# A change to a kernel

A Trainium2 kernel in Tile. Each change is traced through the code before it is run; then its result is given, and at the end why.

## The inputs

From the reference program:

~~~python
D_MODEL = 1024
BATCH = 1
SEQ = 512
DEPTH = 1
SB_HEADS = 8
SB_HEAD_DIM = 64
SB_WIDTH = SB_HEADS * SB_HEAD_DIM
SB_BLOCK = 128
GDN_HEADS = 4
GDN_HEAD_DIM = 128
GDN_WIDTH = GDN_HEADS * GDN_HEAD_DIM
GDN_CHUNK = 64
CONV_K = 4
EPS = 1e-6
SPLIT_SIZES = (3 * SB_WIDTH, SB_WIDTH, 3 * GDN_WIDTH, GDN_WIDTH, GDN_HEADS, GDN_HEADS, D_MODEL, D_MODEL)
N_IN = 3 * SB_WIDTH + SB_WIDTH + 3 * GDN_WIDTH + GDN_WIDTH + 2 * GDN_HEADS + 2 * D_MODEL
DIFF_HEADS = 4
DIFF_HEAD_DIM = 64
DIFF_WIDTH = DIFF_HEADS * 2 * DIFF_HEAD_DIM
FOX_HEADS = 8
FOX_HEAD_DIM = 64
FOX_WIDTH = FOX_HEADS * FOX_HEAD_DIM
MIX_WIDTH = DIFF_WIDTH + FOX_WIDTH
IN_COLS = 3 * DIFF_WIDTH + 3 * FOX_WIDTH + FOX_HEADS
D_FF = 4 * D_MODEL
N_BUCKETS = 32
MAX_DISTANCE = 128
Q_BLOCK = 128
NEG = -1e30
_drawn_inputs = setup_inputs
def setup_inputs(seed=0):
    out = dict(first_inputs(seed))
    for name, value in second_inputs(seed + 1).items():
        if name != "x":
            out[name + "_2"] = value
    return out
def setup_inputs(seed=0):
    import zlib
    import numpy as np
    out = dict(_drawn_inputs(seed))
    spreads = {}
    factors = {'b_f_2': 39.216, 'lam_q1_2': 26.158, 'lam_k1_2': 2.782, 'lam_q2_2': 8.0, 'lam_k2_2': 8.0}
    for name, (base, spread) in spreads.items():
        noise = np.random.default_rng([zlib.crc32(name.encode()), seed]).standard_normal(out[name].shape)
        drawn = base * np.exp(spread * noise) if base else spread * noise
        out[name] = __import__('jax').numpy.asarray(drawn.astype(out[name].dtype))
    for name, factor in factors.items():
        out[name] = (out[name] * factor).astype(out[name].dtype)
    return out
~~~

## The kernel

This version passes the check below. Parts that the changes do not touch are left out, as marked.

~~~python
import math
from contextlib import ExitStack
import concourse.bass as bass
import concourse.tile as tile
from concourse import mybir
from concourse._compat import with_exitstack
F32 = mybir.dt.float32
F32R = mybir.dt.float32r
AF = mybir.ActivationFunctionType
ALU = mybir.AluOpType
P = 128
S = 512
D = 1024
NT = S // P
KD = D // P
EPS = 1e-6
NEG = -1e30
HB = 8
HD = 64
HG = 4
HF = 4
N_BUCKETS = 32
MAX_DISTANCE = 128
LAMBDA_INIT = 0.8 - 0.6 * math.exp(0.0)
GD = 128
class Net:
    def __init__(self, ctx, tc, a, out):
        self.ctx, self.tc, self.nc, self.a, self.out = ctx, tc, tc.nc, a, out
        self.n = 0
        self.banks = {}
    def nm(self, s):
        self.n += 1
        return f"{s}_{self.n}"
    def t(self, pool, shape, dt, tag, bufs=1):
        return pool.tile(list(shape), dt, tag=tag, bufs=bufs, name=self.nm(tag))
    def tmp(self, tag, n=S, dt=F32):
        return self.t(self.tp, [P, n], dt, tag, self.bufs.get(tag, 1))
    def small(self, n, tag="sm", bufs=16):
        return self.t(self.tp, [P, n], F32, tag, bufs)
    def bank(self, tag):
        pool, n = self.banks[tag]
        return self.t(pool, [P, S], F32, tag, n)
    def psum(self, ctx, **banks):
        pool = ctx.enter_context(
            self.tc.tile_pool(name=self.nm("ps"), bufs=1, space=bass.MemoryType.PSUM)
        )
        self.banks.update({tag: (pool, n) for tag, n in banks.items()})
    def consts(self):
        nc, a = self.nc, self.a
        cp = self.cp
        c = lambda n, shape, dt=F32: cp.tile(list(shape), dt, tag=n, name=n)
        self.ones = c("ones", [P, P])
        nc.gpsimd.memset(self.ones, 1.0)
        self.ident = c("ident", [P, P])
        nc.gpsimd.affine_select(
            out=self.ident, in_=self.ones, pattern=[[-1, P]], compare_op=ALU.is_equal,
            fill=0.0, base=0, channel_multiplier=1,
        )
        self.le = c("le", [P, P])
        nc.gpsimd.affine_select(
            out=self.le, in_=self.ones, pattern=[[1, P]], compare_op=ALU.is_ge,
            fill=0.0, base=0, channel_multiplier=-1,
        )
        self.gt = c("gt", [P, P])
        nc.gpsimd.affine_select(
            out=self.gt, in_=self.ones, pattern=[[-1, P]], compare_op=ALU.is_gt,
            fill=0.0, base=0, channel_multiplier=1,
        )
        self.ones_r = c("ones_r", [P, P], F32R)
        nc.vector.tensor_copy(self.ones_r, self.ones)
        self.nones_r = c("nones_r", [P, P], F32R)
        nc.vector.tensor_scalar(self.nones_r, self.ones, -1.0, None, ALU.mult)
        self.ntri_r = c("ntri_r", [P, P], F32R)
        tr = c("tr", [P, P])
        nc.vector.tensor_add(tr, self.gt, self.ident)
        nc.vector.tensor_scalar(self.ntri_r, tr, -1.0, None, ALU.mult)
        self.eps = c("eps", [P, 1])
        nc.gpsimd.memset(self.eps, EPS)
        self.lnqs = c("lnqs", [P, 1])
        nc.gpsimd.memset(self.lnqs, -0.5 * math.log(GD))
        self.pair = {}
        for s in (16, 32):
            m = c(f"pair{s}", [P, P])
            nb = P // (2 * s)
            v = m.rearrange("p (n w) -> p n w", w=2 * s)
            nc.gpsimd.memset(m, 0.0)
            o = self.ones.rearrange("p (n w) -> p n w", w=2 * s)[:, :, s:]
            nc.gpsimd.affine_select(
                out=v[:, :, s:], in_=o, pattern=[[-2 * s, nb], [0, s]],
                compare_op=ALU.is_ge, fill=0.0, base=0, channel_multiplier=1,
            )
            nc.gpsimd.affine_select(
                out=v[:, :, s:], in_=v[:, :, s:], pattern=[[2 * s, nb], [0, s]],
                compare_op=ALU.is_gt, fill=0.0, base=s, channel_multiplier=-1,
            )
            self.pair[s] = m
        self.blk8 = c("blk8", [P, 8])
        nc.vector.tensor_reduce(
            out=self.blk8, in_=self.ident.rearrange("p (g b) -> p b g", b=8),
            axis=mybir.AxisListType.X, op=ALU.add,
        )
    def bcast_row(self, ap, n, tag, bufs=1):
        t = self.t(self.cp, [P, n], F32, tag, bufs)
        self.nc.sync.dma_start(out=t, in_=ap.unsqueeze(0).to_broadcast([P, n]))
        return t
    def load_w(self, src, r0, c0, n=256, extra=None, nk=4):
        nc = self.nc
        ne = extra[1] if extra else 0
        rows = slice(r0, r0 + nk * P)
        raw = self.t(self.wp, [P, nk, n + ne], F32, "raw", 3)
        nc.sync.dma_start(
            out=raw[:, :, :n], in_=src[rows, c0:c0 + n].rearrange("(k p) n -> p k n", p=P)
        )
        if extra:
            nc.sync.dma_start(
                out=raw[:, :, n:],
                in_=src[rows, extra[0]:extra[0] + ne].rearrange("(k p) n -> p k n", p=P),
            )
        hi = self.t(self.wp, [P, nk, n + ne], F32R, "whi", 2)
        lo = self.t(self.wp, [P, nk, n + ne], F32R, "wlo", 2)
        with self.tc.high_priority():
            nc.scalar.copy(hi, raw)
            nc.vector.tensor_sub(lo, raw, hi.bitcast(F32))
        return hi, lo
    def load_cols(self, src, c0, rows=D, n=256, extra=None):
        nk = 1024 // n
        return [self.load_w(src, r0, c0, n, extra, nk) for r0 in range(0, rows, nk * P)]
    def mm3(self, ps, pairs, first=True):
        nc = self.nc
        n = len(pairs)
        for i, (lh, ll, rh, rl) in enumerate(pairs):
            nc.tensor.matmul(ps, lh, rh, start=(first and i == 0), stop=False, skip_group_check=not first)
            nc.tensor.matmul(ps, lh, rl, start=False, stop=False, skip_group_check=not first)
            nc.tensor.matmul(ps, ll, rh, start=False, stop=(i == n - 1), skip_group_check=not first)
    @staticmethod
    def ktiles(w):
        b = 0
        for wh, wl in w:
            yield b, wh, wl
            b += wh.shape[1]
    def proj_b(self, w, j, rhs, n0=0, n1=S, ps=None):
        ps = self.bank("mm") if ps is None else ps
        rh, rl = rhs
        c = slice(j * P, (j + 1) * P)
        self.mm3(ps[:, n0:n1], [
            (wh[:, k, c], wl[:, k, c], rh[:, b + k, n0:n1], rl[:, b + k, n0:n1])
            for b, wh, wl in self.ktiles(w) for k in range(wh.shape[1])
        ])
        return ps
    def proj_a(self, w, t, lhs, n):
        ps = self.bank("mm")
        lh, ll = lhs
        c = slice(t * P, (t + 1) * P)
        self.mm3(ps[:, :n], [
            (lh[:, b + k, c], ll[:, b + k, c], wh[:, k, :n], wl[:, k, :n])
            for b, wh, wl in self.ktiles(w) for k in range(wh.shape[1])
        ])
        return ps
    def split_ps(self, hi, lo, ps, scale=None):
        nc = self.nc
        if scale is None:
            nc.scalar.copy(hi, ps)
            nc.vector.tensor_sub(lo, ps, hi.bitcast(F32))
        else:
            nc.scalar.activation(hi, ps, AF.Copy, scale=scale)
            nc.vector.scalar_tensor_tensor(
                out=lo, in0=ps, scalar=scale, in1=hi.bitcast(F32), op0=ALU.mult, op1=ALU.subtract
            )
    def sigmoid(self, s, x):
        nc = self.nc
        nc.scalar.activation(s, x, AF.Abs)
        nc.scalar.activation(s, s, AF.Exp, scale=-1.0)
        nc.scalar.activation(s, s, AF.Ln, bias=1.0)
        nc.vector.scalar_tensor_tensor(out=s, in0=x, scalar=0.0, in1=s, op0=ALU.min, op1=ALU.subtract)
        nc.scalar.activation(s, s, AF.Exp)
    def silu(self, x, tag):
        s = self.tmp(tag)
        self.sigmoid(s, x)
        self.nc.vector.tensor_mul(x, x, s)
    def rstd(self, ss, n, d):
        nc = self.nc
        l = self.small(n)
        nc.scalar.activation(l, ss, AF.Ln, bias=self.eps, scale=1.0 / d)
        r = self.small(n)
        nc.scalar.activation(r, l, AF.Exp, scale=-0.5)
        return r
    def norm_T(self, x, wb, hT, t, bank="t"):
        nc = self.nc
        h = self.t(self.wp, [P, D], F32, "h", 2)
        ss = self.small(1)
        nc.scalar.activation(h, x, AF.Square, accum_out=ss)
        r = self.rstd(ss, 1, D)
        nc.vector.scalar_tensor_tensor(out=h, in0=x, scalar=r, in1=wb, op0=ALU.mult, op1=ALU.mult)
        for g in range(2):
            ps = self.bank(bank)
            for j in range(4):
                f = (4 * g + j) * P
                nc.tensor.transpose(ps[:, j * P:(j + 1) * P], h[:, f:f + P], self.ident)
            o = (slice(None), slice(4 * g, 4 * g + 4), slice(t * P, (t + 1) * P))
            self.split_ps(hT[0][o], hT[1][o], ps.rearrange("p (k n) -> p k n", k=4))
    def block1(self):
        nc, tc, a = self.nc, self.tc, self.a
        with ExitStack() as ctx:
            lp = ctx.enter_context(tc.tile_pool(name="l1", bufs=1))
            self.lp = lp
            self.tp = ctx.enter_context(tc.tile_pool(name="l1t", bufs=1))
            self.psum(ctx, mm=2, o=1)
            self.bufs = {"g": 4, "l": 2, "av": 2, "ah": 2, "al": 2, "gsb": 2, "sgt": 1}
            wb = self.bcast_row(a["pre_norm_w"][0], D, "nw")
            self.new_hT()
            with ExitStack() as c2:
                self.psum(c2, t=5)
                for t in range(NT):
                    self.norm_T(self.x[:, t], wb, self.hT, t)
                self.g_proj()
                self.g_chain()
            self.sgd = self.t(self.dp, [2, KD // 2, P, 2, S], F32, "sgd")
            self.merges(range(3))
            with ExitStack() as c2:
                self.psum(c2, z=5)
                self.sb()
            self.tail1()
    def g_proj(self):
        nc, a, lp = self.nc, self.a, self.lp
        w_in = a["w_in"][0]
        hT = self.hT
        cw = self.t(lp, [48, P], F32, "cw")
        nc.scalar.dma_start(out=cw, in_=a["conv_w"][0].rearrange("i (c p) -> (i c) p", p=P))
        self.taps = self.t(lp, [P, 48], F32, "taps")
        ps = self.bank("t")
        nc.tensor.transpose(ps[:, :48], cw, self.ident[:48, :48])
        nc.vector.tensor_copy(self.taps, ps[:, :48])
        al = self.bcast_row(a["a_log"][0], HG, "al")
        dt = self.bcast_row(a["dt_bias"][0], HG, "dt")
        self.gnw = self.bcast_row(a["gdn_norm_w"][0], GD, "gnw")
        self.gate = self.t(lp, [P, NT, S], F32, "s8")
        ab = self.t(lp, [P, NT, 8], F32, "ab")
        for u in range(2):
            w = self.load_cols(w_in, 3584 + 256 * u, extra=(4096, 8) if u == 0 else None)
            n = 264 if u == 0 else 256
            for t in range(NT):
                ps = self.proj_a(w, t, hT, n)
                nc.scalar.copy(self.gate[:, t, u * 256:(u + 1) * 256], ps[:, :256])
                if u == 0:
                    nc.vector.tensor_copy(ab[:, t, :], ps[:, 256:264])
        for c in range(NT):
            self.silu(self.gate[:, c], "g")
            gw = self.gate[:, c].rearrange("p (h d) -> p h d", h=HG)
            nc.gpsimd.tensor_tensor(
                out=gw, in0=gw, in1=self.gnw.unsqueeze(1).to_broadcast([P, HG, GD]), op=ALU.mult
            )
        N = NT * HG
        v3 = lambda t: t.rearrange("p (c h) -> p c h", h=HG)
        bc = lambda t: t.unsqueeze(1).to_broadcast([P, NT, HG])
        nea = self.small(HG)
        nc.scalar.activation(nea, al, AF.Exp)
        az = self.small(2 * N, "az", 2)
        z = az.rearrange("p (w c h) -> p w c h", w=2, h=HG)
        nc.vector.tensor_tensor(out=z[:, 0], in0=ab[:, :, 0:4], in1=bc(dt), op=ALU.add)
        nc.vector.tensor_scalar(z[:, 1], ab[:, :, 4:8], -1.0, None, ALU.mult)
        l = self.small(2 * N, "az", 2)
        nc.vector.scalar_tensor_tensor(out=l, in0=az, scalar=-1.0, in1=az, op0=ALU.mult, op1=ALU.min)
# ... lines 263 to 271 left out
        self.kq = self.t(self.big, [P, HG, 2, S], F32, "xr")
        self.vT = self.t(lp, [P, HG, S], F32, "s1")
        dst = {
            "k": (2560, 4, lambda h: self.kq[:, h, 0, :]),
# ... lines 276 to 318 left out
    def g_chain(self):
        nc, tc, a, lp = self.nc, self.tc, self.a, self.lp
        N = NT * HG
# ... lines 322 to 324 left out
        ps = self.bank("t")
# ... lines 326 to 343 left out
        M = self.t(lp, [P, NT, HG, P], F32, "s1")
# ... lines 345 to 390 left out
        B = 16
        mb = self.t(lp, [P, B, B], F32, "mb")
        md_ap = md
        src = bass.AP(tensor=md_ap.tensor, offset=md_ap.offset, ap=[[B * P + B, P], [P, B], [1, B]])
        nc.sync.dma_start(out=mb, in_=src)
        X = self.t(lp, [P, B, B], F32, "X")
# ... lines 397 to 419 left out
        E = self.t(lp, [P, NT, HG, P], F32, "s7")
# ... lines 421 to 444 left out
        H = P // 2
# ... lines 446 to 512 left out
        for c in range(NT):
# ... lines 514 to 519 left out
            self.split_ps(self.oT[0][:, :, ck], self.oT[1][:, :, ck], v4(ps))
    def qk_tile(self, pool, tag, bufs, w_in, cq, ck):
        qk = self.t(pool, [P, 4, S], F32R, tag, bufs)
        for i, (c0, scale) in enumerate(((ck, None), (cq, HD ** -0.5))):
            w = self.load_cols(w_in, c0, n=P)
            ps = self.proj_b(w, 0, self.hT)
            b = 2 * (1 - i)
            self.split_ps(qk[:, b], qk[:, b + 1], ps, scale)
        return qk
    def sb(self):
        nc, a, lp = self.nc, self.a, self.lp
        w_in = a["w_in"][0]
        hT = self.hT
        v = self.t(self.big, [P, 2, NT, S], F32R, "xr")
        for u in range(2):
            w = self.load_cols(w_in, 1024 + 256 * u)
            for t in range(NT):
                ps = self.proj_a(w, t, hT, 256)
                c = slice(u * 256, (u + 1) * 256)
                self.split_ps(v[:, 0, t, c], v[:, 1, t, c], ps[:, :256])
        self.osb = (self.t(lp, [P, HG, S], F32R, "s5"), self.t(lp, [P, HG, S], F32R, "s8"))
        def prep(p):
            qk = self.qk_tile(lp, f"s{3 + p % 2}", 1, w_in, P * p, 512 + P * p)
            w = self.load_cols(w_in, 1536 + P * p, n=P)
            ps = self.proj_b(w, 0, hT)
            g = self.tmp("gsb")
            self.sigmoid(g, ps)
            nc.vector.tensor_mul(g, g, ps)
            return qk, g
        pairs = [prep(0), prep(1)]
        for p in range(HG):
            for e in range(2):
                self.sb_head(p, e, *pairs[p], v)
            if p + 2 < HG:
                pairs.append(prep(p + 2))
            if p == 1:
                self.merges(range(3, 4))
    SBG = (((3, 0, 256), (2, 256, 256)), ((1, 0, 384),), ((0, 0, 512),))
    def sb_head(self, p, e, qk, gate, v):
        nc, lp = self.nc, self.lp
        pe = slice(e * HD, (e + 1) * HD)
# ... lines 561 to 590 left out
        ps = self.bank("o")
        order = (2, 1, 0)
        nmm = 0
        for gi in order:
# ... lines 595 to 609 left out
            for kb, o, w in grp:
# ... lines 611 to 614 left out
                )
            hi = self.tmp("ah", n, F32R)
            lo = self.tmp("al", n, F32R)
            nc.gpsimd.tensor_scalar(hi, av[:, :n], 1.0, 0.0, ALU.mult, ALU.add)
            nc.vector.tensor_sub(lo, av[:, :n], hi.bitcast(F32))
            vc = slice(p * P, (p + 1) * P)
            for kb, o, w in grp:
                for vi, part in ((0, hi), (0, lo), (1, hi)):
                    nmm += 1
                    nc.tensor.matmul(
# ... lines 625 to 630 left out
        nc.vector.tensor_sub(self.osb[1][pe, p], o, self.osb[0][pe, p].bitcast(F32))
    def merges(self, units):
        nc, a = self.nc, self.a
        w_in = a["w_in"][0]
        for u in units:
            for which, c0 in enumerate((4104, 5128)):
                w = self.load_cols(w_in, c0 + 256 * u)
                for j in range(2):
                    ps = self.proj_b(w, j, self.hT)
                    s = self.tmp("sgt")
                    self.sigmoid(s, ps)
                    nc.sync.dma_start(out=self.sgd[which, u, :, j], in_=s)
    def tail1(self):
        nc, a, lp = self.nc, self.a, self.lp
        mg = [(self.t(lp, [P, 4, S], F32R, f"s{i}"), self.t(lp, [P, 4, S], F32R, f"s{j}")) for i, j in ((2, 3), (4, 6))]
        for u in range(4):
            prod = []
            for which, (wb, oT) in enumerate((("w_branch_sb", self.osb), ("w_branch_gdn", self.oT))):
                sg = self.t(self.wp, [P, 2, S], F32, "h", 2)
                nc.sync.dma_start(out=sg, in_=self.sgd[which, u])
                wm = self.load_cols(a[wb][0], 256 * u, rows=512)
                for j in range(2):
                    ps = self.proj_b(wm, j, oT)
                    nc.vector.tensor_mul(sg[:, j], sg[:, j], ps)
                prod.append(sg)
            for j in range(2):
                k = 2 * u + j
                m = prod[0][:, j]
                nc.vector.tensor_add(m, m, prod[1][:, j])
                hi, lo = mg[k // 4][0][:, k % 4], mg[k // 4][1][:, k % 4]
                nc.scalar.copy(hi, m)
                nc.vector.tensor_sub(lo, m, hi.bitcast(F32))
        self.x = self.t(self.big, [P, NT, D], F32, "xr")
        for t in range(NT):
            nc.sync.dma_start(out=self.x[:, t], in_=a["x"][0, t * P:(t + 1) * P, :])
        pw = self.bcast_row(a["post_norm_w"][0], D, "nw")
        self.out_proj(
            a["w_out"][0],
            lambda k, t: (mg[k // 4][0][:, k % 4, t * P:(t + 1) * P], mg[k // 4][1][:, k % 4, t * P:(t + 1) * P]),
            pw, (("s5", 1), ("s8", 1)), "l",
        )
    def out_proj(self, w, lhs, pw, ytags, sqtag):
        nc = self.nc
        yt = [self.t(self.lp, [P, 2, D], F32, tag, bufs) for tag, bufs in ytags]
        y = lambda t: yt[t // 2][:, t % 2]
        ss = self.small(NT * 4, "ss", 2)
        for u in range(4):
            wu = self.load_cols(w, 256 * u)
            for t in range(NT):
                ps = self.bank("mm")
                self.mm3(ps[:, :256], [
                    (*lhs(k, t), wu[k // 4][0][:, k % 4], wu[k // 4][1][:, k % 4]) for k in range(KD)
                ])
                sq = self.tmp(sqtag, 256)
                i = t * 4 + u
                nc.scalar.activation(sq, ps[:, :256], AF.Square, accum_out=ss[:, i:i + 1])
                c = slice(256 * u, 256 * (u + 1))
                nc.vector.tensor_mul(y(t)[:, c], ps[:, :256], pw[:, c])
        for t in range(NT):
            s1 = self.small(1)
            nc.vector.tensor_reduce(out=s1, in_=ss[:, 4 * t:4 * t + 4], axis=mybir.AxisListType.X, op=ALU.add)
            r = self.rstd(s1, 1, D)
            x = self.x[:, t]
            nc.vector.scalar_tensor_tensor(out=x, in0=y(t), scalar=r, in1=x, op0=ALU.mult, op1=ALU.add)
    def block2(self):
        nc, tc, a = self.nc, self.tc, self.a
        with ExitStack() as ctx:
            self.lp = ctx.enter_context(tc.tile_pool(name="l2", bufs=1))
            self.tp = ctx.enter_context(tc.tile_pool(name="l2t", bufs=1))
            self.psum(ctx, mm=2, z=2, t=2, o=2)
            self.bufs = {"s": 6}
            wb = self.bcast_row(a["ln_attn_pre_2"][0], D, "nw")
            self.new_hT()
            for t in range(NT):
                self.norm_T(self.x[:, t], wb, self.hT, t)
            self.tables2()
            self.attn2()
    def new_hT(self):
        self.hT = (self.t(self.big, [P, KD, S], F32R, "hTh"), self.t(self.big, [P, KD, S], F32R, "hTl"))
    def tables2(self):
        nc, a, lp = self.nc, self.a, self.lp
        lv = self.tmp("s", 4 * HD)
        lq = lv.rearrange("p (w v d) -> p w v d", w=2, v=2)
        for v, names in enumerate((("lam_q1_2", "lam_q2_2"), ("lam_k1_2", "lam_k2_2"))):
            for w, name in enumerate(names):
                nc.sync.dma_start(out=lq[:, w, v], in_=a[name][0].unsqueeze(0).to_broadcast([P, HD]))
        pr = self.tmp("s", 2 * HD)
        pv = pr.rearrange("p (w d) -> p w d", w=2)
        nc.vector.tensor_mul(pv, lq[:, :, 0], lq[:, :, 1])
        le = self.small(2)
        nc.vector.tensor_reduce(out=le, in_=pv, axis=mybir.AxisListType.X, op=ALU.add)
        nc.scalar.activation(le, le, AF.Exp)
        self.nlam = self.t(lp, [P, 1], F32, "nlam")
        nc.vector.tensor_scalar(self.nlam, le[:, 0:1], -1.0, -LAMBDA_INIT, ALU.mult, ALU.add)
        nc.vector.tensor_add(self.nlam, self.nlam, le[:, 1:2])
        self.sg = self.t(lp, [P, 1], F32, "sg")
        nc.sync.dma_start(out=self.sg, in_=a["subln_g_2"][0].unsqueeze(1))
        nc.vector.tensor_scalar(self.sg, self.sg, 1.0 - LAMBDA_INIT, None, ALU.mult)
        self.mean_r = self.t(lp, [P, P], F32R, "mean_r")
        nc.vector.tensor_scalar(self.mean_r, self.ones, 1.0 / (2 * HD), None, ALU.mult)
        NB = N_BUCKETS
        rb = self.t(lp, [NB + 1, HF], F32, "rb")
        nc.sync.dma_start(out=rb[:NB], in_=a["rel_bias_2"])
        nc.gpsimd.memset(rb[NB:], NEG)
        rw = self.t(self.tp, [NB + 1, HF, P], F32, "s", 6)
        nc.vector.tensor_copy(rw, rb.unsqueeze(2).to_broadcast([NB + 1, HF, P]))
        W = S + P
        oh = self.t(self.wp, [NB + 1, W], F32, "h", 2)
        nc.sync.dma_start(out=oh, in_=a["onehot"])
        self.bias = self.t(lp, [P, HF, S], F32, "bias")
        for h in range(HF):
            r = self.t(self.wp, [P, W], F32, "h", 2)
            for c0, c1 in ((0, S), (S, W)):
                ps = self.bank("t")
                nc.tensor.matmul(ps[:, :c1 - c0], rw[:, h], oh[:, c0:c1], start=True, stop=True)
                nc.scalar.copy(r[:, c0:c1], ps[:, :c1 - c0])
            rd = self.t(self.dp, [P, W], F32, f"rd{h}")
            nc.sync.dma_start(out=rd, in_=r)
            nc.sync.dma_start(
                out=self.bias[:, h],
                in_=bass.AP(tensor=rd.tensor, offset=rd.offset + P - 1, ap=[[W - 1, P], [1, S]]),
            )
    def attn2(self):
        nc, a, lp = self.nc, self.a, self.lp
        w_in = a["w_in_2"][0]
        hT = self.hT
        def values(c0, extra=None):
            v = self.t(lp, [P, 2, NT, S], F32R, "v", 2)
            ex = None
            if extra:
                ex = self.t(lp, [P, NT, extra[1]], F32, "fl")
            for u in range(2):
                w = self.load_cols(w_in, c0 + 256 * u, extra=extra if u == 0 else None)
                n = 256 + (extra[1] if extra and u == 0 else 0)
                for t in range(NT):
                    ps = self.proj_a(w, t, hT, n)
                    c = slice(u * 256, (u + 1) * 256)
                    self.split_ps(v[:, 0, t, c], v[:, 1, t, c], ps[:, :256])
                    if n > 256:
                        nc.vector.tensor_copy(ex[:, t], ps[:, 256:n])
            return v, ex
        self.aT = []
        for hf in range(2):
            t = self.t(lp, [P, 2, 2 * hf + 2, 2 * P], F32R, f"aT{hf}")
            z = self.tmp("s", P)
            nc.gpsimd.memset(z, 0.0)
            for w in range(2):
                nc.vector.tensor_copy(t[:, w, 2 * hf + 1, 0:P], z)
            self.aT.append(t)
        mixd = self.t(lp, [P, 2, HF, S], F32R, "mixd")
        dv, _ = values(2 * S)
        qk = lambda c0, p: self.qk_tile(lp, "qk", 3, w_in, c0 + P * p, c0 + S + P * p)
        tiles = [qk(0, 0), qk(0, 1), qk(0, 2)]
        done = None
        for h in range(HF):
            po = self.diff_head(h, tiles[h], dv)
            if done:
                self.diff_norm(*done, mixd)
            done = (h, po)
            if h == 0:
                tiles.append(qk(0, 3))
            if h == 1:
                fv, fl = values(5 * S, extra=(6 * S, 2 * HF))
            if h == 2:
                tiles = tiles[:4] + [qk(3 * S, 0)]
                self.fox_cum(fl)
            if h == 3:
                tiles.append(qk(3 * S, 1))
                self.diff_norm(*done, mixd)
        mixf = self.t(lp, [P, 2, HF, S], F32R, "v", 2)
        for p in range(HF):
            for e in range(2):
                self.fox_head(p, e, tiles[4 + p], fv, mixf)
            if p + 2 < HF:
                tiles.append(qk(3 * S, p + 2))
        pw = self.bcast_row(a["ln_attn_post_2"][0], D, "nw")
        mix = lambda k: (mixd if k < 4 else mixf)
        self.out_proj(
            a["w_out_2"][0],
            lambda k, t: tuple(mix(k)[:, w, k % 4, t * P:(t + 1) * P] for w in range(2)),
            pw, (("qk", 3), ("qk", 3)), "s",
        )
    def scores(self, qk, pe, i):
        ps = self.bank("z")
        n = max(2 * P, (i + 1) * P)
        qc = slice(i * P, (i + 1) * P)
        self.mm3(ps[:, :n], [(qk[pe, 0, qc], qk[pe, 1, qc], qk[pe, 2, :n], qk[pe, 3, :n])])
        return ps
    def softmax(self, ps, bias, n, s1):
        nc = self.nc
        s = self.tmp("s")
        m = self.small(1)
        nc.vector.tensor_tensor_reduce(
            s[:, :n], ps[:, :n], bias, -1.0, 3.0e38, ALU.add, ALU.min, m
        )
        nc.scalar.activation(s[:, :n], s[:, :n], AF.Exp, bias=m, scale=-1.0, accum_out=s1)
        return s
    def transposed(self, p, i):
        nc = self.nc
        ps = self.bank("t")
        for kb in range(i + 1):
            c = slice(kb * P, (kb + 1) * P)
            nc.tensor.transpose(ps[:, c], p[:, c], self.ident)
        a = self.aT[i // 2]
        c = slice((i % 2) * P, (i % 2 + 1) * P)
        n = (i + 1) * P
        self.split_ps(a[:, 0, :i + 1, c], a[:, 1, :i + 1, c], ps[:, :n].rearrange("p (k q) -> p k q", q=P))
    def weighted(self, po, v, vc, hf):
        nc = self.nc
        a = self.aT[hf]
        nk = 2 * hf + 2
        for kb in range(nk):
            for x, (vi, ai) in enumerate(((0, 0), (0, 1), (1, 0))):
                nc.tensor.matmul(
                    po[:, 2 * P * hf:2 * P * (hf + 1)], v[:, vi, kb, vc], a[:, ai, kb],
                    start=(hf == 0 and kb == 0 and x == 0), stop=(kb == nk - 1 and x == 2),
                    skip_group_check=True,
                )
    def diff_head(self, h, qk, dv):
        nc = self.nc
        po = None
        for i in range(NT):
            n = (i + 1) * P
            sums = self.small(2)
            p = []
            for w in range(2):
                ps = self.scores(qk, slice(w * HD, (w + 1) * HD), i)
                p.append(self.softmax(ps, self.bias[:, h, S - n:], n, sums[:, w:w + 1]))
            r = self.small(2)
            nc.vector.reciprocal(r, sums)
            nc.vector.tensor_scalar(r[:, 1:2], r[:, 1:2], self.nlam, None, ALU.mult)
            nc.vector.tensor_scalar(p[1][:, :n], p[1][:, :n], r[:, 1:2], None, ALU.mult)
            nc.vector.scalar_tensor_tensor(
# ... lines 864 to 876 left out
        sq = r
# ... lines 878 to 880 left out
        hi, lo = t[:, 0], t[:, 1]
        nc.scalar.copy(hi, sq)
        nc.vector.tensor_sub(lo, sq, hi.bitcast(F32))
        ps = self.bank("o")
        nc.tensor.matmul(ps, self.mean_r, hi, start=True, stop=False)
        nc.tensor.matmul(ps, self.mean_r, lo, start=False, stop=True)
        nc.scalar.activation(r, ps, AF.Ln, bias=self.eps)
# ... lines 888 to 891 left out
    def fox_cum(self, fl):
        nc, a, lp = self.nc, self.a, self.lp
        F = 2 * HF
        N = NT * F
# ... lines 896 to 904 left out
        ps = self.bank("t")
# ... lines 906 to 915 left out
        ps = self.bank("t")
        for c in range(NT):
            nc.tensor.transpose(ps[:F, c * P:(c + 1) * P], self.cum[:, c], self.ident)
        row = self.t(self.tp, [F, S], F32, "s", 6)
        nc.scalar.activation(row, ps[:F], AF.Copy, scale=-1.0)
        self.rowd = self.t(self.dp, [F, S], F32, "rowd")
        nc.sync.dma_start(out=self.rowd, in_=row)
    def fox_head(self, pr, e, qk, fv, mixf):
        nc = self.nc
        pe = slice(e * HD, (e + 1) * HD)
        h = 2 * pr + e
        nck = self.t(self.wp, [P, S], F32, "h", 2)
        nc.sync.dma_start(out=nck, in_=self.rowd[h].unsqueeze(0).to_broadcast([P, S]))
        po = None
        fbs = self.t(self.lp, [P, NT, S], F32, "bias")
        for i in range(NT):
            n = (i + 1) * P
            fb = fbs[:, i]
            nc.scalar.activation(fb[:, :n], nck[:, :n], AF.Identity, bias=self.cum[:, i, h:h + 1])
            d = fb[:, n - P:n]
            nc.gpsimd.affine_select(
                out=d, in_=d, pattern=[[-1, P]], compare_op=ALU.is_ge, fill=NEG, base=0, channel_multiplier=1
            )
            ps = self.scores(qk, pe, i)
            s1 = self.small(1)
            p = self.softmax(ps, fb[:, :n], n, s1)
            r = self.small(1)
            nc.vector.reciprocal(r, s1)
            nc.vector.tensor_scalar(p[:, :n], p[:, :n], r, None, ALU.mult)
            self.transposed(p, i)
            if i % 2:
                if po is None:
                    po = self.bank("o")
                self.weighted(po, fv, slice(pr * P, (pr + 1) * P), i // 2)
        self.split_ps(mixf[pe, 0, pr], mixf[pe, 1, pr], po[pe, :])
    def mlp(self):
        nc, tc, a = self.nc, self.tc, self.a
        w_up, w_down = a["w_up_2"][0], a["w_down_2"][0]
        KF = w_up.shape[1] // P
        with ExitStack() as ctx:
            lp = ctx.enter_context(tc.tile_pool(name="l3", bufs=1))
            self.lp = self.tp = lp
            self.psum(ctx, mm=4, o=4)
            self.bufs = {"s": 4, "uh": 5, "ul": 5}
            wb = self.bcast_row(a["ln_mlp_pre_2"][0], D, "nw")
            pw = self.bcast_row(a["ln_mlp_post_2"][0], D, "nw")
            self.new_hT()
            for t in range(NT):
                self.norm_T(self.x[:, t], wb, self.hT, t, "o")
            us = []
            for u in range(KF // 2):
                w = self.load_cols(w_up, 256 * u)
                bank = [None, None]
                if u == 0:
                    for n0 in (0, S // 2):
                        for j in range(2):
                            bank[j] = self.proj_b(w, j, self.hT, n0, n0 + S // 2, bank[j])
                for j in range(2):
                    ps = bank[j] if u == 0 else self.proj_b(w, j, self.hT)
                    ut = self.t(lp, [P, S], F32, f"u{2 * u + j}")
                    nc.scalar.activation(ut, ps, AF.Relu)
                    nc.vector.tensor_mul(ut, ut, ps)
                    us.append(ut)
            y0 = self.t(lp, [P, NT, S], F32, "y0")
            ss = self.small(2 * NT, "ss", 2)
            H = D // 2
            for half in range(2):
                acc = [self.bank(b) for b in (("o",) * 4 if half == 0 else ("mm",) * 4)]
                hc = slice(half * H, (half + 1) * H)
                last = KF - 4 if half else KF
                pend = []
                for k2 in range(0, KF, 2):
                    wh, wl = self.load_w(w_down, k2 * P, half * H, n=H, nk=2)
                    for k in (k2, k2 + 1):
                        uh = self.tmp("uh", dt=F32R)
                        ul = self.tmp("ul", dt=F32R)
                        nc.scalar.copy(uh, us[k])
                        nc.vector.tensor_sub(ul, us[k], uh.bitcast(F32))
                        step = (k, uh, ul, wh[:, k - k2], wl[:, k - k2])
                        if k < last:
                            for t in range(NT):
                                self.down(acc[t], step, t, KF)
                        else:
                            pend.append(step)
                for t in range(NT):
                    for step in pend:
                        self.down(acc[t], step, t, KF)
                    sq = self.tmp("s")
                    nc.scalar.activation(sq, acc[t], AF.Square, accum_out=ss[:, 2 * t + half:2 * t + half + 1])
                    y = y0[:, t] if half == 0 else self.tmp("s")
                    nc.vector.tensor_mul(y, acc[t], pw[:, hc])
                    if half == 0:
                        continue
                    s1 = self.small(1)
                    nc.vector.tensor_add(s1, ss[:, 2 * t:2 * t + 1], ss[:, 2 * t + 1:2 * t + 2])
                    r = self.rstd(s1, 1, D)
                    for v, c in ((y0[:, t], slice(0, H)), (y, hc)):
                        nc.vector.scalar_tensor_tensor(
                            out=v, in0=v, scalar=r, in1=self.x[:, t, c], op0=ALU.mult, op1=ALU.add
                        )
                        nc.sync.dma_start(out=self.out[0, t * P:(t + 1) * P, c], in_=v)
    def down(self, acc, step, t, KF):
        nc = self.nc
        k, uh, ul, wh, wl = step
        c = slice(t * P, (t + 1) * P)
        nc.tensor.matmul(acc, uh[:, c], wh, start=(k == 0), stop=False)
        nc.tensor.matmul(acc, uh[:, c], wl, start=False, stop=False)
        nc.tensor.matmul(acc, ul[:, c], wh, start=False, stop=(k == KF - 1))
    def build(self, upto=2):
        tc, ctx, nc, a = self.tc, self.ctx, self.nc, self.a
        self.cp = ctx.enter_context(tc.tile_pool(name="const", bufs=1))
        self.wp = ctx.enter_context(tc.tile_pool(name="w", bufs=1))
        self.big = ctx.enter_context(tc.tile_pool(name="big", bufs=1))
        self.tp = self.wp
        self.dp = ctx.enter_context(tc.tile_pool(name="dram", bufs=1, space=bass.MemoryType.DRAM))
        nc.scalar.preload_act_table_set("natural_log_exp_and_others")
        x = self.t(self.big, [P, NT, D], F32, "xr")
        for t in range(NT):
            nc.sync.dma_start(out=x[:, t], in_=a["x"][0, t * P:(t + 1) * P, :])
        self.consts()
        self.x = x
        self.block1()
        if upto == 1:
            for t in range(NT):
                nc.sync.dma_start(out=self.out[0, t * P:(t + 1) * P, :], in_=self.x[:, t])
            return
        self.block2()
        self.mlp()
def onehot():
    import numpy as np
    W = S + P
    d = S - 1 - np.arange(W)
    half = N_BUCKETS // 2
    large = half + np.floor(
        np.log(np.maximum(d, 1) / half) / math.log(MAX_DISTANCE / half) * (N_BUCKETS - half) + 1e-9
    )
    b = np.where(d < half, d, np.minimum(large, N_BUCKETS - 1)).astype(np.int64)
    b = np.where(d < 0, N_BUCKETS, b)
    m = np.zeros((N_BUCKETS + 1, W), np.float32)
    m[b, np.arange(W)] = 1.0
    return m
@with_exitstack
def kernel_body(ctx: ExitStack, tc: tile.TileContext, ins: dict, out: bass.AP):
    Net(ctx, tc, ins, out).build()
_INS = [
    "x", "pre_norm_w", "post_norm_w", "w_in", "conv_w", "a_log", "dt_bias", "gdn_norm_w", "w_branch_sb",
    "w_branch_gdn", "w_out", "ln_attn_pre_2", "w_in_2", "b_f_2", "lam_q1_2", "lam_k1_2", "lam_q2_2", "lam_k2_2",
    "subln_g_2", "rel_bias_2", "w_out_2", "ln_attn_post_2", "ln_mlp_pre_2", "w_up_2", "w_down_2", "ln_mlp_post_2",
]
def kernel(**inputs):
# ... lines 1066 to 1075 left out
    for name, a in arrays.items():
        aps[name] = nc.dram_tensor(f"in_{name}_dram", a.shape, _mybir.dt.from_np(a.dtype), kind="ExternalInput").ap()
    shape = arrays["x"].shape
    out = nc.dram_tensor("out_0_dram", shape, _mybir.dt.float32, kind="ExternalOutput").ap()
    with _tile.TileContext(nc) as tc:
        kernel_body(tc, aps, out)
    r = _run(nc, [{f"in_{n}_dram": a for n, a in arrays.items()}], core_ids=[0])
    return r.results[0]["out_0_dram"]
~~~

## The check

Each version is built for the chip and then run in the instruction-level simulator with its race detector on. The run must end, and the outputs must be finite and agree with the reference within bounds. A version can fail by a data race, a semaphore race, a deadlock, NaN or inf, wrong values, a read of memory that it has not written, or a refusal by the build. The simulator fills memory that was never written with NaN and refuses most reads of bytes that still belong to an earlier tile. Tile gives a tile its slot at its first write; tiles of one tag take their slots in the order in which the code first writes them, while other ready work may be reordered; a deadlock over slots is found when the kernel is built.

## Change 1, to the kernel above

~~~diff
--- before.py
+++ after.py
@@ -36,15 +36,15 @@
     def tmp(self, tag, n=S, dt=F32):
         return self.t(self.tp, [P, n], dt, tag, self.bufs.get(tag, 1))
     def small(self, n, tag="sm", bufs=16):
-        return self.t(self.tp, [P, n], F32, tag, bufs)
+        return self.t(self.wp, [P, n], F32, tag, bufs)
     def bank(self, tag):
-        pool, n = self.banks[tag]
+        pool, tag, n = self.banks[tag]
         return self.t(pool, [P, S], F32, tag, n)
     def psum(self, ctx, **banks):
         pool = ctx.enter_context(
             self.tc.tile_pool(name=self.nm("ps"), bufs=1, space=bass.MemoryType.PSUM)
         )
-        self.banks.update({tag: (pool, n) for tag, n in banks.items()})
+        self.banks.update({tag: (pool, tag, n) for tag, n in banks.items()})
     def consts(self):
         nc, a = self.nc, self.a
         cp = self.cp
@@ -101,9 +101,11 @@
         )
     def bcast_row(self, ap, n, tag, bufs=1):
         t = self.t(self.cp, [P, n], F32, tag, bufs)
-        self.nc.sync.dma_start(out=t, in_=ap.unsqueeze(0).to_broadcast([P, n]))
+        return self.fill_row(t, ap)
+    def fill_row(self, t, ap):
+        self.nc.sync.dma_start(out=t, in_=ap.unsqueeze(0).to_broadcast([P, t.shape[-1]]))
         return t
-    def load_w(self, src, r0, c0, n=256, extra=None, nk=4):
+    def load_w(self, src, r0, c0, n=256, extra=None, nk=4, dst=None):
         nc = self.nc
         ne = extra[1] if extra else 0
         rows = slice(r0, r0 + nk * P)
@@ -116,8 +118,7 @@
                 out=raw[:, :, n:],
                 in_=src[rows, extra[0]:extra[0] + ne].rearrange("(k p) n -> p k n", p=P),
             )
-        hi = self.t(self.wp, [P, nk, n + ne], F32R, "whi", 2)
-        lo = self.t(self.wp, [P, nk, n + ne], F32R, "wlo", 2)
+        hi, lo = dst or [self.t(self.wp, [P, nk, n + ne], F32R, tag, 2) for tag in ("whi", "wlo")]
         with self.tc.high_priority():
             nc.scalar.copy(hi, raw)
             nc.vector.tensor_sub(lo, raw, hi.bitcast(F32))
@@ -198,18 +199,17 @@
                 nc.tensor.transpose(ps[:, j * P:(j + 1) * P], h[:, f:f + P], self.ident)
             o = (slice(None), slice(4 * g, 4 * g + 4), slice(t * P, (t + 1) * P))
             self.split_ps(hT[0][o], hT[1][o], ps.rearrange("p (k n) -> p k n", k=4))
-    def block1(self):
+    def block1(self, c_ps):
         nc, tc, a = self.nc, self.tc, self.a
         with ExitStack() as ctx:
             lp = ctx.enter_context(tc.tile_pool(name="l1", bufs=1))
             self.lp = lp
             self.tp = ctx.enter_context(tc.tile_pool(name="l1t", bufs=1))
-            self.psum(ctx, mm=2, o=1)
             self.bufs = {"g": 4, "l": 2, "av": 2, "ah": 2, "al": 2, "gsb": 2, "sgt": 1}
-            wb = self.bcast_row(a["pre_norm_w"][0], D, "nw")
+            wb = self.nw
             self.new_hT()
             with ExitStack() as c2:
-                self.psum(c2, t=5)
+                self.psum(c2, t=5, o=1)
                 for t in range(NT):
                     self.norm_T(self.x[:, t], wb, self.hT, t)
                 self.g_proj()
@@ -217,8 +217,9 @@
             self.sgd = self.t(self.dp, [2, KD // 2, P, 2, S], F32, "sgd")
             self.merges(range(3))
             with ExitStack() as c2:
-                self.psum(c2, z=5)
+                self.psum(c2, z=5, o=1)
                 self.sb()
+            self.psum(c_ps, z=2, t=2, o=2)
             self.tail1()
     def g_proj(self):
         nc, a, lp = self.nc, self.a, self.lp
@@ -663,48 +664,56 @@
         self.x = self.t(self.big, [P, NT, D], F32, "xr")
         for t in range(NT):
             nc.sync.dma_start(out=self.x[:, t], in_=a["x"][0, t * P:(t + 1) * P, :])
-        pw = self.bcast_row(a["post_norm_w"][0], D, "nw")
+        pw = [self.fill_row(self.tmp("g"), a["post_norm_w"][0, i * S:(i + 1) * S]) for i in range(2)]
         self.out_proj(
             a["w_out"][0],
             lambda k, t: (mg[k // 4][0][:, k % 4, t * P:(t + 1) * P], mg[k // 4][1][:, k % 4, t * P:(t + 1) * P]),
             pw, (("s5", 1), ("s8", 1)), "l",
-        )
-    def out_proj(self, w, lhs, pw, ytags, sqtag):
+            [self.t(lp, [P, KD, 256], F32R, tag) for tag in ("s1", "s7")], a["ln_attn_pre_2"][0],
+        )
+    def out_proj(self, w, lhs, pw, ytags, sqtag, wlast, wnext):
         nc = self.nc
         yt = [self.t(self.lp, [P, 2, D], F32, tag, bufs) for tag, bufs in ytags]
         y = lambda t: yt[t // 2][:, t % 2]
         ss = self.small(NT * 4, "ss", 2)
-        for u in range(4):
-            wu = self.load_cols(w, 256 * u)
+        wb = self.bcast_row(wnext, D, "nw")
+        units = [self.load_cols(w, 256 * u) for u in range(3)]
+        for i in range(2):
+            self.load_w(w, i * S, 768, dst=[t[:, 4 * i:4 * i + 4] for t in wlast])
+        units.append([wlast])
+        def one(u, t):
+            ps = self.bank("mm")
+            self.mm3(ps[:, :256], [
+                (*lhs(b + k, t), wh[:, k], wl[:, k])
+                for b, wh, wl in self.ktiles(units[u]) for k in range(wh.shape[1])
+            ])
+            sq = self.tmp(sqtag, 256)
+            i = t * 4 + u
+            nc.scalar.activation(sq, ps[:, :256], AF.Square, accum_out=ss[:, i:i + 1])
+            c = slice(256 * u, 256 * (u + 1))
+            cp = slice(256 * (u % 2), 256 * (u % 2 + 1))
+            nc.vector.tensor_mul(y(t)[:, c], ps[:, :256], pw[u // 2][:, cp])
+        for u in range(2):
             for t in range(NT):
-                ps = self.bank("mm")
-                self.mm3(ps[:, :256], [
-                    (*lhs(k, t), wu[k // 4][0][:, k % 4], wu[k // 4][1][:, k % 4]) for k in range(KD)
-                ])
-                sq = self.tmp(sqtag, 256)
-                i = t * 4 + u
-                nc.scalar.activation(sq, ps[:, :256], AF.Square, accum_out=ss[:, i:i + 1])
-                c = slice(256 * u, 256 * (u + 1))
-                nc.vector.tensor_mul(y(t)[:, c], ps[:, :256], pw[:, c])
+                one(u, t)
+        self.new_hT()
         for t in range(NT):
+            one(2, t)
+            one(3, t)
             s1 = self.small(1)
             nc.vector.tensor_reduce(out=s1, in_=ss[:, 4 * t:4 * t + 4], axis=mybir.AxisListType.X, op=ALU.add)
             r = self.rstd(s1, 1, D)
             x = self.x[:, t]
             nc.vector.scalar_tensor_tensor(out=x, in0=y(t), scalar=r, in1=x, op0=ALU.mult, op1=ALU.add)
-    def block2(self):
+            self.norm_T(x, wb, self.hT, t)
+    def block2(self, c_ps):
         nc, tc, a = self.nc, self.tc, self.a
         with ExitStack() as ctx:
             self.lp = ctx.enter_context(tc.tile_pool(name="l2", bufs=1))
             self.tp = ctx.enter_context(tc.tile_pool(name="l2t", bufs=1))
-            self.psum(ctx, mm=2, z=2, t=2, o=2)
             self.bufs = {"s": 6}
-            wb = self.bcast_row(a["ln_attn_pre_2"][0], D, "nw")
-            self.new_hT()
-            for t in range(NT):
-                self.norm_T(self.x[:, t], wb, self.hT, t)
             self.tables2()
-            self.attn2()
+            self.attn2(c_ps)
     def new_hT(self):
         self.hT = (self.t(self.big, [P, KD, S], F32R, "hTh"), self.t(self.big, [P, KD, S], F32R, "hTl"))
     def tables2(self):
@@ -750,7 +759,7 @@
                 out=self.bias[:, h],
                 in_=bass.AP(tensor=rd.tensor, offset=rd.offset + P - 1, ap=[[W - 1, P], [1, S]]),
             )
-    def attn2(self):
+    def attn2(self, c_ps):
         nc, a, lp = self.nc, self.a, self.lp
         w_in = a["w_in_2"][0]
         hT = self.hT
@@ -803,12 +812,17 @@
                 self.fox_head(p, e, tiles[4 + p], fv, mixf)
             if p + 2 < HF:
                 tiles.append(qk(3 * S, p + 2))
-        pw = self.bcast_row(a["ln_attn_post_2"][0], D, "nw")
+        self.c2.close()
+        self.psum(c_ps, m2=2, o=4)
+        self.banks["t"] = self.banks["o"]
+        pw = self.t(lp, [P, 2, S], F32, "pw")
+        self.fill_row(pw.rearrange("p a b -> p (a b)"), a["ln_attn_post_2"][0])
         mix = lambda k: (mixd if k < 4 else mixf)
+        wl = self.t(lp, [P, 2, KD, 256], F32R, "v", 2)
         self.out_proj(
             a["w_out_2"][0],
             lambda k, t: tuple(mix(k)[:, w, k % 4, t * P:(t + 1) * P] for w in range(2)),
-            pw, (("qk", 3), ("qk", 3)), "s",
+            [pw[:, 0], pw[:, 1]], (("qk", 3), ("qk", 3)), "s", [wl[:, 0], wl[:, 1]], a["ln_mlp_pre_2"][0],
         )
     def scores(self, qk, pe, i):
         ps = self.bank("z")
@@ -955,23 +969,20 @@
         with ExitStack() as ctx:
             lp = ctx.enter_context(tc.tile_pool(name="l3", bufs=1))
             self.lp = self.tp = lp
-            self.psum(ctx, mm=4, o=4)
             self.bufs = {"s": 4, "uh": 5, "ul": 5}
-            wb = self.bcast_row(a["ln_mlp_pre_2"][0], D, "nw")
             pw = self.bcast_row(a["ln_mlp_post_2"][0], D, "nw")
-            self.new_hT()
-            for t in range(NT):
-                self.norm_T(self.x[:, t], wb, self.hT, t, "o")
             us = []
             for u in range(KF // 2):
                 w = self.load_cols(w_up, 256 * u)
-                bank = [None, None]
+                bank = [self.bank(("mm", "m2")[u % 2]) for _ in range(2)]
                 if u == 0:
                     for n0 in (0, S // 2):
                         for j in range(2):
-                            bank[j] = self.proj_b(w, j, self.hT, n0, n0 + S // 2, bank[j])
+                            self.proj_b(w, j, self.hT, n0, n0 + S // 2, bank[j])
                 for j in range(2):
-                    ps = bank[j] if u == 0 else self.proj_b(w, j, self.hT)
+                    ps = bank[j]
+                    if u:
+                        self.proj_b(w, j, self.hT, ps=ps)
                     ut = self.t(lp, [P, S], F32, f"u{2 * u + j}")
                     nc.scalar.activation(ut, ps, AF.Relu)
                     nc.vector.tensor_mul(ut, ut, ps)
@@ -980,7 +991,7 @@
             ss = self.small(2 * NT, "ss", 2)
             H = D // 2
             for half in range(2):
-                acc = [self.bank(b) for b in (("o",) * 4 if half == 0 else ("mm",) * 4)]
+                acc = [self.bank(b) for b in (("o",) * 4 if half == 0 else ("mm", "mm", "m2", "m2"))]
                 hc = slice(half * H, (half + 1) * H)
                 last = KF - 4 if half else KF
                 pend = []
@@ -1032,14 +1043,19 @@
         x = self.t(self.big, [P, NT, D], F32, "xr")
         for t in range(NT):
             nc.sync.dma_start(out=x[:, t], in_=a["x"][0, t * P:(t + 1) * P, :])
+            if t == 0:
+                self.nw = self.bcast_row(a["pre_norm_w"][0], D, "nw")
         self.consts()
         self.x = x
-        self.block1()
+        self.psum(ctx, mm=2)
+        self.c2 = ExitStack()
+        c3 = ctx.enter_context(ExitStack())
+        self.block1(self.c2)
         if upto == 1:
             for t in range(NT):
                 nc.sync.dma_start(out=self.out[0, t * P:(t + 1) * P, :], in_=self.x[:, t])
             return
-        self.block2()
+        self.block2(c3)
         self.mlp()
 def onehot():
     import numpy as np
~~~

### Trace

**1. Hunks in order.**
- `small` moves to pool `w` (printed tags `sm`, `az`, `ss`). `bank`/`psum` store `(pool, tag, n)`.
- `fill_row` is split out of `bcast_row`. `load_w` gains `dst`.
- `block1`: `o=1` moves into the two inner PSUM scopes, then `z=2,t=2,o=2` opens in `c_ps`.
- `tail1`: `pw` becomes two `g` tiles, and the last weight columns go to tags `s1`/`s7`.
- `out_proj`: three weight units are named up front, a fourth goes to `wlast`. The units 2 and 3 and the next norm run per `t`, with `new_hT` between.
- `block2` drops its norm. `attn2` closes `self.c2`, opens `m2=2,o=4`, aliases `t` to `o`, adds `pw` (4096 bytes), and takes `wl` from tag `v`.
- `mlp`: banks alternate `mm`/`m2`; the second half uses `mm,mm,m2,m2`.
- `build`: early `nw`, persistent `mm=2`, stacks `self.c2` and `c3`.

**2. PSUM banks.** The GDN phase has 2 + 5 + 1 = 8. `merges(range(3))` uses only `mm`. The `sb` phase has 2 + 5 + 1 = 8. From `tail1` to the end of fox the count is 2 + 2 + 2 + 2 = 8. After `self.c2.close()` it is 2 + 2 + 4 = 8, and `mlp` adds none. The Trainium skill gives eight banks of 2 KiB per partition ("PSUM — Partial Sum Buffer"), so every phase just fits.

**3. Stale bank names.** `out_proj` in `tail1` calls `self.bank("t")` through `norm_T`; `self.psum(c_ps, z=2, t=2, o=2)` ran just before, so it names a live pool. In `attn2` the second `out_proj` finds `self.banks["t"] = self.banks["o"]`, which is `(pool, "o", 4)`. Since `bank` now unpacks the tag, the tile carries `o` and shares its four slots. No additional bank is made. No `z` is requested after the close.

**4. Pool scopes.** The `c_ps` pool opens while `l1` and `l1t` are open and outlives them. Does that reuse live memory? The survivors are PSUM, the closed ones SBUF. Within PSUM the order is `mm`, then the `c2` pool, closed before `m2/o` opens; within SBUF it is `const, w, big, l1, l1t`, closed in reverse. Each memory is last-in first-out. Whether the builder wants one order over both memories is not printed, so a small risk remains.

**5. Six `whi` tiles over two slots.** `units = [self.load_cols(w, 256 * u) for u in range(3)]` names hi1..hi6 before any matmul in the text, and `wlo` likewise. Is it a cycle?
- hi1, hi2 (unit 0) get slots. hi3 waits for the release of hi1, thus for the matmuls `one(0, 0..3)`.
- Those read hi1, hi2 and `mg`, write `mm`, and are drained by `sq` and `y`. None reads hi3 or later.
- They are ready work and may run ahead of the waiting copy. Unit 1 then loads, `one(1, 0..3)` runs, and hi5, hi6 load.
- `raw` has three slots and eight tiles. raw4 follows the copy of raw1; raw6 needs raw3 copied, hence hi1 released; raw7 and raw8 follow raw4 and raw5. Every wait points to an earlier unit.
- In the loop `t = 0..3`, units 2 and 3 need hi5, hi6 and `wlast`, with no further load.

The order is acyclic.

**6. `wlast` in block 1.** `[P, KD, 256]` is 2048 elements, 8192 bytes, equal to `s1` (`[P, HG, S]`) and `s7` (`[P, NT, HG, P]`). Could the slot's former owner still be needed? The tags of `oT` are in left-out lines. Even if it held one, its last reads are the branch matmuls of `tail1`, which do not need `wlast`. `mg` sits in `s2,s3,s4,s6`, and `y` in `s5,s8`. No overlap of live tiles.

**7. `wlast` in block 2.** Tag `v`, two slots: `dv`, `fv`, `mixf`, `wl`. The third takes the slot of `dv` after the last `diff_head`; the fourth takes that of `fv` after the last `weighted`. `mixf` stays live in the other. `wl` is 2·8·256·4 = 16384 bytes, the size of `v`.

**8. Indices of the fourth unit.** i = 0: rows 0..511 to k 0..3; i = 1: rows 512..1023 to k 4..7, columns 768..1023. `units[3]` is `[wlast]`; `ktiles` yields b = 0 with `wh.shape[1]` = 8, so `lhs(0..7, t)` meets k 0..7. For units 0..2 b is 0, then 4. The group has 24 matmuls with one start and one stop. Both halves are complete before use, and `hi.bitcast(F32)` on a slice occurs elsewhere with `osb`. These are the same SBUF operands for ScalarE and VectorE.

**9. Norm weights.** `pw[u // 2][:, cp]`: u = 0 takes 0..255 of half 0, u = 1 takes 256..511, u = 2 takes 0..255 of half 1, u = 3 takes 256..511. That equals the old `pw[:, c]`. `fill_row` takes the width from `t.shape[-1]`: 512, 1024, and 1024 for the flattened `pw`. Tag `nw` has one slot: pre_norm, ln_attn_pre, ln_mlp_pre, ln_mlp_post, each finished reading before the next needs the slot. `wb` no longer shares with `pw` in `out_proj`, as needed.

**10. New `hT`.** `new_hT` sits after units 0 and 1. The old block-1 `hT` is last read by `sb` and `merges(range(3, 4))`; the old block-2 one by `qk(3 * S, 3)`. Both precede `out_proj`. All four t write all eight k blocks through `split_ps`. `attn2` and `mlp` take `self.hT` afterwards. For t = 0, `ss[:, 0:4]` is complete after `one(3, 0)`; for t = 3, `ss[:, 12:16]` likewise. `x` is updated before `norm_T(x, ...)` reads it.

**11. MLP banks.** u = 0: `mm` twice; u = 1: `m2` twice; u = 31/2 rounds to the last u = 15: `m2`. For u = 0 each bank takes two sequential 256-column groups; the second start clears only bits, not data, as the Trainium skill says of `first_mm` ("PSUM — Partial Sum Buffer"). The first group is already complete. That last u needs stating properly: KF = 32 gives u = 0..15. The down half 0 takes `o`×4 after the norm transposes release; half 1 takes `mm,mm,m2,m2`, free after the up projection. No cycle.

**12. SBUF in block 2.** Visible bytes per partition:
- `w` without `sm`: 12672 + 8448 + 8448 + 8192 + 384 (`az`, `ss`) = 38144.
- `const`: about 9920. `big`: 49152.
- `l2`: bias 8192, v 32768, aT 12288, mixd 16384, qk 24576, pw 4096, small ones about 864 = 99168. `l2t`: 12288.
- Sum 208672. The Trainium skill gives about 208 KiB usable ("SBUF — State Buffer"), leaving about 4,100.

Printed `sm` tiles are at most 4 wide, 16 × 32 = 512 bytes. Left-out `small` calls may be wider; the slot would have to exceed about 260 bytes, about 65 floats, to overflow. Left-out lines of `fox_cum` may also add tiles. The total cannot be completed, so this stays open but leans towards fitting. Block 1 hardly grows. The MLP is about 97.2 KB + 65536 + 8192 + 28672, well under.

**13. Small tiles across blocks.** With `sm` now one ring of 16, does a long-lived one stall it? `le` ends in `nlam`, which has its own tag; `out_proj` uses six per `t`, each consumed in the same trip. `ss` has three tiles over two slots, and the first is dead by `mlp`.

**14. Weighing.** No printed line gives a fault. The riskiest new accesses are the six weight tiles over two slots, closed because `one(0, t)` reads only unit 0 and is ready before hi3 is needed. The residual risks are the block-2 space and the crossed scopes. Forecast: the version passes.

Verdict before the run: it passes the check (chance of passing: 80 in 100).

### Result

The version passed the check.

## Why change 1 passed

A near version was refused by the build:

~~~text
ValueError: Not enough space for pool "ps_1372" with 20 kb per partition, max_allocated=0 in MemoryType.PSUM. There was 6 banks left
  Pool allocated at kernel.py:44
  line 1097, in kernel: kernel_body(tc, aps, out)
~~~

From that version to this one:

~~~diff
--- before.py
+++ after.py
@@ -39,5 +39,5 @@
         return self.t(self.wp, [P, n], F32, tag, bufs)
     def bank(self, tag):
-        pool, n = self.banks[tag]
+        pool, tag, n = self.banks[tag]
         return self.t(pool, [P, S], F32, tag, n)
     def psum(self, ctx, **banks):
@@ -45,5 +45,5 @@
             self.tc.tile_pool(name=self.nm("ps"), bufs=1, space=bass.MemoryType.PSUM)
         )
-        self.banks.update({tag: (pool, n) for tag, n in banks.items()})
+        self.banks.update({tag: (pool, tag, n) for tag, n in banks.items()})
     def consts(self):
         nc, a = self.nc, self.a
~~~

The easiest place to break is PSUM space after `self.c2.close()`. There `self.psum(c_ps, m2=2, o=4)` opens beside the persistent `mm=2`: 2 + 2 + 4 = 8 banks, every bank the Trainium skill's PSUM page gives. Then `self.banks["t"] = self.banks["o"]` lets `norm_T`, whose default bank is `"t"`, draw from the `o` slots. That adds nothing only if the tile is tagged `o`. `pool, tag, n = self.banks[tag]` rebinds `tag` to the stored `"o"`, so the transposes share its four slots.

In the near version `pool, n = self.banks[tag]` left `tag` as `"t"`. `self.t(pool, [P, S], F32, tag, n)` then asked the same pool for a new tag `t` with four buffers. The pool became m2 2 + o 4 + t 4 = 10 banks of 2 KiB, which is the message's 20 kb. `mm` holds two of eight, which is its "6 banks left". The rule comes from the code and the message: slots belong to a tag within its pool. The two changed lines, one in `bank` and one in `psum`, are the whole difference.

On a chip. No chip run of this version is shown, and a pass in the simulator leaves that open.

The trace in hindsight. The forecast was right. Step 3 decided it: "the tile carries `o` and shares its four slots. No additional bank is made." Step 2's totals of 8 make any extra tag fatal, which the near run confirms. 

The pass settles step 4's doubt about crossed scopes and step 12's about block 2 space. The visible sum recounts to 208672, leaving about 4,100 of about 212,800, and the unseen `small` widths did not overflow it. It also agrees with step 5's acyclic order of six `whi` tiles over two slots. Step 6 (tags of `oT`) and step 12 (`fox_cum`, wider `sm` tiles) leaned on left-out lines.

To carry over. When one bank name is aliased to another pool entry, check which tag the tile is finally created under, and, where each buffer is one 2 KiB bank as here, add up every tag's buffers in that pool and in the other open PSUM pools against the eight PSUM banks.
